# Rework of the start-up phase: load order, split of the first weight chunk, first matmuls, PE warm-up and the first key/value scaling

A Trainium2 kernel in raw Bass, reviewed for correctness before it was run.

## The reference

~~~python
import jax, jax.numpy as jnp
from jax import lax
import numpy as np
D_MODEL = 1024
BATCH = 1
SEQ = 512
DEPTH = 2
N_MIXERS = 2
HEAD_DIM = 64
N_Q_HEADS = D_MODEL // HEAD_DIM
N_KV_HEADS = N_Q_HEADS // 4
GROUP = N_Q_HEADS // N_KV_HEADS
ROT_DIM = HEAD_DIM // 4
ROPE_THETA = 500000.0
WINDOW = 128
BLOCK = 128
IDX_HEADS = 8
IDX_DIM = 64
IDX_ROT_DIM = IDX_DIM // 4
TOPK_MAX = 256
D_FF = 4 * D_MODEL
EPS = 1e-6
N_A = (DEPTH + 1) // 2
N_B = DEPTH // 2
QD = N_Q_HEADS * HEAD_DIM
KVD = N_KV_HEADS * HEAD_DIM
A_IN = QD + 2 * KVD
B_SPLITS = [QD, QD + KVD, QD + 2 * KVD, QD + 2 * KVD + IDX_HEADS * IDX_DIM,
            QD + 2 * KVD + IDX_HEADS * IDX_DIM + IDX_DIM]
B_IN = B_SPLITS[-1] + IDX_HEADS
kernel_name = "hybrid_swa_sink_dsa_trunk"
def rmsnorm(x, g):
    xf = x.astype(jnp.float32)
    y = xf * lax.rsqrt(jnp.mean(xf * xf, axis=-1, keepdims=True) + EPS)
    return (y * g.astype(jnp.float32)).astype(x.dtype)
def partial_rope(x, pos, rot_dim):
    inv = ROPE_THETA ** (-jnp.arange(0, rot_dim, 2, dtype=jnp.float32) / rot_dim)
    ang = pos.astype(jnp.float32)[..., None] * inv
    cos = jnp.cos(ang)[:, :, None, :]
    sin = jnp.sin(ang)[:, :, None, :]
    half = rot_dim // 2
    x1 = x[..., :half].astype(jnp.float32)
    x2 = x[..., half:rot_dim].astype(jnp.float32)
    rot = jnp.concatenate([x1 * cos - x2 * sin, x2 * cos + x1 * sin], axis=-1)
    return jnp.concatenate([rot.astype(x.dtype), x[..., rot_dim:]], axis=-1)
def sliding_window_sink_attention(h, pos, w_in, w_out, sinks):
    B, S, _ = h.shape
    nb = S // BLOCK
    proj = h @ w_in
    q, k, v = jnp.split(proj, [QD, QD + KVD], axis=-1)
    q = partial_rope(q.reshape(B, S, N_Q_HEADS, HEAD_DIM), pos, ROT_DIM)
    k = partial_rope(k.reshape(B, S, N_KV_HEADS, HEAD_DIM), pos, ROT_DIM)
    qb = q.reshape(B, nb, BLOCK, N_KV_HEADS, GROUP, HEAD_DIM)
    kb = k.reshape(B, nb, BLOCK, N_KV_HEADS, HEAD_DIM)
    vb = v.reshape(B, nb, BLOCK, N_KV_HEADS, HEAD_DIM)
    def with_prev(t):
        prev = jnp.concatenate([jnp.zeros_like(t[:, :1]), t[:, :-1]], axis=1)
        return jnp.concatenate([prev, t], axis=2)
    kk, vv = with_prev(kb), with_prev(vb)
    scores = jnp.einsum('bnqhgd,bnkhd->bnhgqk', qb, kk).astype(jnp.float32) * (HEAD_DIM ** -0.5)
    r = jnp.arange(BLOCK)[:, None] + BLOCK
    c = jnp.arange(2 * BLOCK)[None, :]
    diff = r - c
    within = (diff >= 0) & (diff < WINDOW)
    blk = jnp.arange(nb)[:, None, None]
    valid = within[None] & ((blk > 0) | (c[None] >= BLOCK))
    scores = jnp.where(valid[None, :, None, None], scores, -jnp.inf)
    sink = sinks.astype(jnp.float32).reshape(1, 1, N_KV_HEADS, GROUP, 1, 1)
    m = jnp.maximum(jnp.max(scores, axis=-1, keepdims=True), sink)
    p = jnp.exp(scores - m)
    probs = p / (jnp.sum(p, axis=-1, keepdims=True) + jnp.exp(sink - m))
    out = jnp.einsum('bnhgqk,bnkhd->bnqhgd', probs.astype(vv.dtype), vv)
    return out.reshape(B, S, QD) @ w_out
def dsa_sparse_attention(h, pos, w_in, w_out):
    B, S, _ = h.shape
    nb = S // BLOCK
    n_sel = min(TOPK_MAX, S // 4)
    proj = h @ w_in
    q, k, v, qi, ki, wi = jnp.split(proj, B_SPLITS, axis=-1)
    q = partial_rope(q.reshape(B, S, N_Q_HEADS, HEAD_DIM), pos, ROT_DIM)
    k = partial_rope(k.reshape(B, S, N_KV_HEADS, HEAD_DIM), pos, ROT_DIM)
    v = v.reshape(B, S, N_KV_HEADS, HEAD_DIM)
    qi = partial_rope(qi.reshape(B, S, IDX_HEADS, IDX_DIM), pos, IDX_ROT_DIM)
    ki = partial_rope(ki.reshape(B, S, 1, IDX_DIM), pos, IDX_ROT_DIM)[:, :, 0]
    wi = wi * ((IDX_HEADS ** -0.5) * (IDX_DIM ** -0.5))
    qb = jnp.moveaxis(q.reshape(B, nb, BLOCK, N_KV_HEADS, GROUP, HEAD_DIM), 1, 0)
    qib = jnp.moveaxis(qi.reshape(B, nb, BLOCK, IDX_HEADS, IDX_DIM), 1, 0)
    wib = jnp.moveaxis(wi.reshape(B, nb, BLOCK, IDX_HEADS), 1, 0)
    key_pos = jnp.arange(S)
    def block(args):
        q_blk, qi_blk, wi_blk, i = args
        t = i * BLOCK + jnp.arange(BLOCK)
        logits = jnp.einsum('bthd,bsd->bths', qi_blk, ki).astype(jnp.float32)
        score = jnp.einsum('bths,bth->bts', jax.nn.relu(logits), wi_blk.astype(jnp.float32))
        score = jnp.where(key_pos[None, None, :] <= t[None, :, None], score, -jnp.inf)
        _, idx = lax.top_k(score, n_sel)
        sel_ok = idx <= t[None, :, None]
        k_sel = jax.vmap(lambda kb_, ib_: kb_[ib_])(k, idx)
        v_sel = jax.vmap(lambda vb_, ib_: vb_[ib_])(v, idx)
        s = jnp.einsum('bthgd,btkhd->bhgtk', q_blk, k_sel).astype(jnp.float32) * (HEAD_DIM ** -0.5)
        s = jnp.where(sel_ok[:, None, None], s, -jnp.inf)
        pr = jax.nn.softmax(s, axis=-1)
        return jnp.einsum('bhgtk,btkhd->bthgd', pr.astype(v_sel.dtype), v_sel)
    outs = lax.map(block, (qb, qib, wib, jnp.arange(nb)))
    out = jnp.moveaxis(outs, 0, 1).reshape(B, S, QD)
    return out @ w_out
def squared_relu_mlp(h, w_up, w_down):
    a = jax.nn.relu(h @ w_up)
    return (a * a) @ w_down
def setup_inputs(seed: int = 0) -> dict:
    key = jax.random.key(seed)
    ks = jax.random.split(key, 10)
    f32 = jnp.float32
    x = jax.random.normal(ks[0], (BATCH, SEQ, D_MODEL), f32)
    positions = jnp.broadcast_to(jnp.arange(SEQ, dtype=jnp.int32)[None, :], (BATCH, SEQ))
    norm_gains = 1.0 + 0.05 * jax.random.normal(ks[1], (DEPTH, 4, D_MODEL), f32)
    w_mlp_up = jax.random.normal(ks[2], (DEPTH, D_MODEL, D_FF), f32) * D_MODEL ** -0.5
    w_mlp_down = jax.random.normal(ks[3], (DEPTH, D_FF, D_MODEL), f32) * D_FF ** -0.5
    a_w_in = jax.random.normal(ks[4], (N_A, D_MODEL, A_IN), f32) * D_MODEL ** -0.5
    a_w_out = jax.random.normal(ks[5], (N_A, QD, D_MODEL), f32) * QD ** -0.5
    a_sinks = 0.5 * jax.random.normal(ks[6], (N_A, N_Q_HEADS), f32)
    b_w_in = jax.random.normal(ks[7], (N_B, D_MODEL, B_IN), f32) * D_MODEL ** -0.5
    b_w_out = jax.random.normal(ks[8], (N_B, QD, D_MODEL), f32) * QD ** -0.5
    return {"x": x, "positions": positions, "norm_gains": norm_gains,
            "w_mlp_up": w_mlp_up, "w_mlp_down": w_mlp_down,
            "a_w_in": a_w_in, "a_w_out": a_w_out, "a_sinks": a_sinks,
            "b_w_in": b_w_in, "b_w_out": b_w_out}
def reference(x, positions, norm_gains, w_mlp_up, w_mlp_down, a_w_in, a_w_out, a_sinks, b_w_in, b_w_out):
    ia = 0
    ib = 0
    for layer in range(DEPTH):
        g = norm_gains[layer]
        hn = rmsnorm(x, g[0])
        if layer % N_MIXERS == 0:
            mix = sliding_window_sink_attention(hn, positions, a_w_in[ia], a_w_out[ia], a_sinks[ia])
            ia += 1
        else:
            mix = dsa_sparse_attention(hn, positions, b_w_in[ib], b_w_out[ib])
            ib += 1
        x = x + rmsnorm(mix, g[1])
        hn = rmsnorm(x, g[2])
        x = x + rmsnorm(squared_relu_mlp(hn, w_mlp_up[layer], w_mlp_down[layer]), g[3])
    return x
_drawn_inputs = setup_inputs
def setup_inputs(seed=0):
    import zlib
    import numpy as np
    out = dict(_drawn_inputs(seed))
    spreads = {}
    factors = {'a_sinks': 2.935}
    for name, (base, spread) in spreads.items():
        noise = np.random.default_rng([zlib.crc32(name.encode()), seed]).standard_normal(out[name].shape)
        drawn = base * np.exp(spread * noise) if base else spread * noise
        out[name] = __import__('jax').numpy.asarray(drawn.astype(out[name].dtype))
    for name, factor in factors.items():
        out[name] = (out[name] * factor).astype(out[name].dtype)
    return out
~~~

## The kernel before

This version passed the check below.

Parts that the change does not touch are left out, as marked.

~~~python
import concourse.bass as bass
from concourse import mybir
from contextlib import ExitStack
P = 128
D, SEQ, DEPTH = 1024, 512, 2
NH, NKV, HD = 16, 4, 64
GROUP = NH // NKV
FF = 4 * D
IDX_HEADS, IDX_DIM = 8, 64
TOPK = min(256, SEQ // 4)
EPS = 1e-6
KT = D // P
NB = SEQ // P
QD, KVD = NH * HD, NKV * HD
SCALE = HD ** -0.5
IDX_SCALE = IDX_HEADS ** -0.5 * IDX_DIM ** -0.5
ROT, HALF_ROT = HD // 4, HD // 8
NEG = -1.0e30
TAKEN = -3.0e38
UNIT = 4 * 512
QUARTERS = 4
HID = FF // QUARTERS // P
UPS, PARTS, LAST = 4, 7, QUARTERS - 1
LAYER_TILES = 8 * QUARTERS + 8
KI_COLS = IDX_DIM + IDX_HEADS
PI = 3.141592653589793
TWO_PI_PARTS = (6.25, 0.033203125, 2 * PI - 6.25 - 0.033203125)
ROUND = 12582912.0
PI_IN = 3.1415925
TRIG_OPS = 11
HALF = SEQ // 2
HALVES = (slice(0, HALF), slice(HALF, SEQ))
EVERY = slice(0, SEQ)
U = {"in0": 0, "out0": 6, "mlp0": 10, "qi": 51, "ki": 53, "in1": 54, "out1": 60, "mlp1": 64}
FIRSTS = {"in0": 0, "out0": 3, "mlp0": 5, "qi": 15, "ki": 16, "in1": 16, "out1": 19, "mlp1": 21}
PRODUCTS = (("A11", "B11"), ("S1", "T1"), ("S2", "T2"), ("S4", "B22"), ("A12", "B21"), ("S3", "T3"), ("A22", "T4"))
A_PLACE = (0, 1, 2, 3, 0, 1, 2)
S_ORDER = (("S1", 0), ("S2", 0), ("S1", 1), ("S2", 1), ("S4", 0), ("S4", 1))
T_ORDERED = ("T1", "T2", "T4")
PHASE = (("part", 0), ("up", 0), ("part", 1), ("up", 1), ("part", 2), ("up", 2), ("part", 3), ("part", 4), ("up", 3), ("part", 5),
# ... lines 41 to 57 left out
B_PLACE = {"B12": 0, "T1": 1, "B21": 0, "T4": 0, "B11": 1, "T2": 1, "B22": 2, "T3": 3}
DOWN_PLACE = (2, 1, 3, 0)
# ... lines 60 to 79 left out
RAW = raw_loads()
PAIRS = (((0, 0), (0, 1), (0, 2), (1, 0), (1, 1), (1, 2), (0, 3), (1, 3)),
         ((0, 0), (1, 0), (0, 1), (1, 1), (0, 2), (1, 2), (0, 3), (1, 3)))
TURNS = 16
PT_PLACES = 8
PROB_PLACES = 3
# ... lines 86 to 90 left out
PT_AT = [0]
# ... lines 92 to 96 left out
FILL_IN = (12, 20)
FILL = ({-1: (0, 1), 0: (2, 3), 1: (4,), 2: (5,), 3: (6,), 4: (7,), 5: (8,), 6: (9,), 7: (10,), 8: (11,),
# ... lines 99 to 101 left out
Q_TURN = ({-1: ((1, 0), (1, 1)), 1: ((1, 2),), 2: ((1, 3),), 4: ((2, 0),), 5: ((2, 1),), 8: ((2, 2),), 9: ((2, 3),)},
          {-1: ((2, 0),), 0: ((2, 1),), 4: ((2, 2),), 5: ((2, 3),)})
H_TURN = ({13: (0,), 15: (1,)}, {11: (0,), 15: (1,)})
SPLITS = ({-1: (4,), 1: (5,), 6: (6,), 8: (7,), 9: (8,), 10: (9,)}, {1: (60,), 4: (61,), 5: (62,), 6: (63,)})
NEXT_SLOT = (5, 6, 7)
COPIES_FIRST = (7,)
POOL_UNITS = (60, 61, 62, 63)
FILL_OUT = (12, 4)
def in_step(layer, s):
    return s // 8, (s % 4) // 2, 2 * ((s % 8) // 4) + s % 2
def q_no(layer, c, j):
    return 4 * (c - 1) + j if not layer else 7 + 4 * c + j
def d_no(layer, what, a, j):
    if not layer:
        return 4 * a + j if what == "in" else 12 + 2 * j + a
# ... lines 117 to 137 left out
T_ORDER = (t_order(0), t_order(1))
def t_bank(layer, use):
    return 2 + 4 * layer + T_ORDER[layer].index(use) % 2
def d_bank(layer, d):
    if not layer and d in (2, 3):
        return s_bank(0, d - 2)
# ... lines 144 to 154 left out
def down_bank(layer, c, j):
    return ((j if c else j + 4) + 4 * layer) % 8
def blk(j):
    return slice(j * P, (j + 1) * P)
def hybrid_trunk(nc, x, x_turned, positions, gains, gains_turned, w_up, w_down, a_in, a_out, sinks, b_in, b_out, consts, out):
    f32, f32r, i32 = mybir.dt.float32, mybir.dt.float32r, mybir.dt.int32
    ALU, ACT = mybir.AluOpType, mybir.ActivationFunctionType
    ctx = ExitStack()
    with ctx:
# ... lines 164 to 174 left out
        def sem(name):
            return ctx.enter_context(nc.semaphore(name))
        X = sb("X", [NB, D])
# ... lines 178 to 211 left out
        G = sb("G", [D])
# ... lines 213 to 225 left out
        banks = [ctx.enter_context(nc.psum_tensor(f"bank{i}", [P, 512], f32)) for i in range(8)]
# ... lines 227 to 229 left out
        xs, xs_eps, rs_x = small[:, 12:16], small[:, 16:20], small[:, 20:24]
        msx, msx_sq, msx_eps = small[:, 24:28], small[:, 28:32], small[:, 32:36]
        sq = small[:, 36:44].rearrange("p (j c) -> p j c", j=NB)
        sq_sum, rs_y = small[:, 44:48], small[:, 52:56]
        sink, neg_sink = small[:, 64:80], small[:, 80:96]
        neg_max, row_sum, inv_sum = (small[:, c:c + 12].rearrange("p (s r) -> p s r", s=3) for c in (96, 112, 128))
        x_in = [sem(f"x_in{j}") for j in range(NB)]
        xt_in = [sem(f"xt_in{k}") for k in range(KT)]
        const_in, pos_in, sink_in, gains_in, post_gain_in = (sem("const_in"), sem("pos_in"), sem("sink_in"), sem("gains_in"),
                                                            sem("post_gain_in"))
        w_in = [sem(f"w_in{n}") for n in range(5)]
        w_hi_done, w_lo_done, first_half_done = sem("w_hi_done"), sem("w_lo_done"), sem("first_half_done")
        start_in, start_hi_done, start_lo_done = [sem(f"start_in{n}") for n in range(8)], sem("start_hi_done"), sem("start_lo_done")
        out_lo_done = sem("out_lo_done")
        setup_v, setup_g, trig_v, trig = sem("setup_v"), sem("setup_g"), sem("trig_v"), sem("trig")
        h_t, h_hi, h_lo = sem("h_t"), sem("h_hi"), sem("h_lo")
        xs_done, xs_added, rs_x_done = sem("xs_done"), sem("xs_added"), sem("rs_x_done")
        d_done, kv_out, q_out, y_out = sem("d_done"), sem("kv_out"), sem("q_out"), sem("y_out")
        rope_v, k_roped, q_roped = sem("rope_v"), sem("k_roped"), sem("q_roped")
        k_t, k_hi_done, k_lo_done = sem("k_t"), sem("k_hi_done"), sem("k_lo_done")
        q_t, q_hi_done, q_lo_done = sem("q_t"), sem("q_hi_done"), sem("q_lo_done")
        ki_out, ki_tok_t, ki_tok_out, ki_roped, ki_twice_done = (sem("ki_out"), sem("ki_tok_t"), sem("ki_tok_out"),
                                                                 sem("ki_roped"), sem("ki_twice_done"))
        ki_t, ki_hi_done, ki_lo_done, wi_done = sem("ki_t"), sem("ki_hi_done"), sem("ki_lo_done"), sem("wi_done")
        idx_ready, idx_relu, idx_acc, top_v = sem("idx_ready"), sem("idx_relu"), sem("idx_acc"), sem("top_v")
# ... lines 255 to 268 left out
        block = ctx.enter_context(nc.Block())
        def gain(layer, n, k):
            c = (layer * 4 + n) * KT + k
            return gT[:, c:c + 1]
        def in_reg(layer):
            return regions[layer]
        def q_reg(layer):
            return regions[1 - layer]
        def stage_of(u):
            return max((name for name in U if U[name] <= u), key=lambda name: U[name])
        def w_place(u):
            name = stage_of(u)
            n = u - U[name]
# ... lines 282 to 400 left out
        def y_of(j, c):
            return acc[:, ((0, 3) if j < 2 else (2, 1))[c], j % 2, :]
        def halves(w):
            return (t.rearrange("p (k n) -> p k n", k=4) for t in w)
        def width(layer, i):
            return len(key_blocks(layer, i)) * P
        NORMS = {1: (0, 1), 2: (0, 3), 3: (1, 1), 4: (1, 3)}
# ... lines 408 to 420 left out
        def _(sp):
# ... lines 422 to 429 left out
            def plain(w, row, col):
                v = w[row:row + 512, col:col + 512].rearrange("(k p) n -> p k n", p=P)
                return lambda a: v[64 * a:64 * a + 64]
            def load_in(layer, n):
                w = b_in if layer else a_in
                c, h = n // 2, n % 2
# ... lines 436 to 444 left out
            def load_gain(norm):
# ... lines 446 to 449 left out
                v = gains[r0:r0 + KT, :].rearrange("(o k) p -> o (k p)", o=1)
                sp.dma_start(G[:], v.broadcast_to([P, D])).then_inc(post_gain_in, 16)
            def load_mlp(layer):
                u0 = U[f"mlp{layer}"]
# ... lines 454 to 491 left out
                        fetch_down(n, "B12")
                    else:
                        fetch(down_unit(layer, 0), down_source(n, 0, 0))
                        sp.wait_ge(*t_of(layer, q, "T4", 1))
                        fetch(down_unit(layer, 1), down_source(n, 1, 0))
                        sp.wait_ge(b_lo_done, part_no(layer, q, 5, 1))
                        fetch(down_unit(layer, 2), down_source(n, 0, 1))
                        sp.wait_ge(b_lo_done, part_no(layer, q, 6, 1))
                        fetch(down_unit(layer, 3), down_source(n, 1, 1))
            for k in range(KT):
                rows = slice(P * k, P * k + P)
                sp.dma_start(xt[:, k, :], x_turned[rows, :]).then_inc(xt_in[k], 16)
                sp.dma_start(w_raw[:, k // 4, 512 * (k % 4):512 * (k % 4) + 512], a_in[rows, QD:QD + 512]).then_inc(start_in[k], 16)
            for j in range(NB):
                sp.dma_start(X[:, j, :], x[blk(j), :]).then_inc(x_in[j], 16)
            for n in range(2, 6):
                load_in(0, n)
            load_gain(1)
            load_out(0)
            load_mlp(0)
            sp.wait_ge(*low_of(U["qi"] - 3))
            fetch(U["qi"], plain(b_in, 0, QD + 2 * KVD))
            sp.wait_ge(*low_of(U["qi"] - 1))
            fetch(U["qi"] + 1, plain(b_in, 512, QD + 2 * KVD))
            u = U["ki"]
            dst = w_raw[:, 1, 0:KT * KI_COLS].rearrange("p (k n) -> p k n", k=KT)
            c0 = QD + 2 * KVD + IDX_HEADS * IDX_DIM
            src = b_in[:, c0:c0 + KI_COLS].rearrange("(k p) n -> p k n", p=P)
            sp.wait_ge(*low_of(u - 2))
# ... lines 521 to 529 left out
            for j in range(NB):
                for c in range(2):
                    sp.wait_ge(x_new, 24 + 2 * j + c + 1)
                    sp.dma_start(out[blk(j), 512 * c:512 * c + 512], X[:, j, 512 * c:512 * c + 512]).then_inc(out_in, 16)
            sp.wait_ge(out_in, 16 * 2 * NB)
        @block.gpsimd
        def _(pool):
# ... lines 537 to 551 left out
            def rope(v, cos_b, sin_b, h, done):
# ... lines 553 to 558 left out
                roped.append((done, ropes[done]))
                nc.gpsimd.tensor_tensor(t, v, cos_b, ALU.mult).then_inc(rope_v, 1)
                nc.gpsimd.tensor_tensor(u[:, :, 0:HALF_ROT], v[:, :, HALF_ROT:ROT], sin_b[:, :, 0:HALF_ROT], ALU.mult).then_inc(rope_v, 1)
                nc.gpsimd.tensor_tensor(u[:, :, HALF_ROT:ROT], v[:, :, 0:HALF_ROT], sin_b[:, :, HALF_ROT:ROT], ALU.mult).then_inc(rope_v, 1)
                n_rope[0] += 1
                pool.wait_ge(rope_v, 3 * n_rope[0])
# ... lines 565 to 579 left out
            def normed(layer, n):
                N = 16 * layer + n
                W = width(layer, turn(layer, n)[1])
                pool.wait_ge(inv_done, N + 1)
                for c in range(4):
                    v = probs[:, N % 3, c, 0:W]
                    nc.gpsimd.tensor_tensor(v, v, inv_sum[:, N % 3, c:c + 1].to_broadcast([P, W]), ALU.mult).then_inc(p_done, 1)
            def gained(norm, j, c):
                v = y_of(j, c)
                pool.wait_ge(post_gain_in, 16 * norm)
                if c == 0:
                    pool.wait_ge(sq_done, 8 * (norm - 1) + j + 1)
                    nc.gpsimd.tensor_tensor(v, v, G[:, 0:512], ALU.mult).then_inc(yg_done, 1)
                else:
                    pool.wait_ge(tile_out, LAYER_TILES * (norm // 2) - 4 + j + 1)
                    if j >= 2:
                        pool.wait_ge(x_new, 8 * (norm - 1) + 2 * (j - 2) + 2)
                    nc.gpsimd.tensor_tensor(yg[:, j % 2, :], v, G[:, 512:1024], ALU.mult).then_inc(yg_done, 1)
            def split_low(u):
                w_h, w_l = (t.rearrange("p (k n) -> p k n", k=4) for t in w_place(u))
# ... lines 600 to 607 left out
            def put_sinks(n):
                p, i, rh = turn(0, n)
                W = width(0, i)
                if n >= 3:
                    pool.wait_ge(pt_ready, PT_AT[n - 2])
                elif n == 0:
                    pool.wait_ge(setup_v, 3)
                    pool.wait_ge(h_lo, 8)
                hs = neg_sink[:, 8 * p:8 * p + 8].rearrange("p (a r) -> p a r", a=2)[:, :, 2 * rh:2 * rh + 2]
                nc.gpsimd.tensor_copy(probs[:, n % 3, :, W:W + 1].rearrange("p (a r) o -> p a (r o)", a=2), hs).then_inc(sink_put, 1)
            def x_squares(layer):
                pool.wait_ge(xs_done, 8 * layer + 8)
                nc.gpsimd.tensor_tensor(msx, xs, eps4, ALU.add).then_inc(msx_v, 1)
                pool.wait_ge(msx_v, 3 * layer + 1)
                nc.gpsimd.tensor_tensor(msx_sq, msx, msx, ALU.mult).then_inc(msx_v, 1)
                pool.wait_ge(msx_v, 3 * layer + 2)
                nc.gpsimd.tensor_tensor(msx_eps, msx_sq, eps4, ALU.mult).then_inc(msx_v, 1)
            for layer in range(DEPTH):
                norm = 2 * layer + 1
# ... lines 627 to 671 left out
                rstd_y(norm, 2)
                rstd_y(norm, 3)
                x_squares(layer)
            for j in range(NB):
                gained(4, j, 0)
            for j in range(NB):
                if j < 3:
                    gained(4, j, 1)
                rstd_y(4, j)
        @block.scalar
        def _(act):
            act.dma_start(gT[:], gains_turned).then_inc(gains_in, 16)
            act.dma_start(pos_i[:], positions).then_inc(pos_in, 16)
            act.dma_start(ident[:], consts).then_inc(const_in, 16)
            act.dma_start(sink, sinks.broadcast_to([P, NH])).then_inc(sink_in, 16)
            def start_high(k):
                act.wait_ge(xt_in[k], 16)
                nc.scalar.activation(in_reg(0)[0][:, k, :], xt[:, k, :], ACT.Copy).then_inc(h_hi, 1)
            def start_split(u, ks):
                for k in ks:
                    cs = slice(512 * k, 512 * k + 512)
                    act.wait_ge(start_in[4 * u + k], 16)
                    nc.scalar.activation(w_hi[:, u, cs], w_raw[:, u, cs], ACT.Copy, scale=gain(0, 0, 4 * u + k)).then_inc(start_hi_done, 1)
            def split(u):
                whole = raw(RAW[u][0])
                name, n = stage_of(u), u - U[stage_of(u)]
                layer = 1 if u >= U["qi"] else 0
                w_h = w_place(u)[0]
                act.wait_ge(*loaded(u))
                if name[:3] == "mlp" and n < 2:
# ... lines 702 to 716 left out
            def high(norm, j):
                layer = norm // 2
                for h in range(2):
                    act.wait_ge(h_t, h_no(norm, j, h) - 7)
                    bank = banks[t_bank(layer, ("h", norm, j, h))]
                    nc.scalar.activation(h_place(h_reg(norm)[0], j, h), bank[:].rearrange("p (k n) -> p k n", k=4),
                                         ACT.Copy).then_inc(h_hi, 1)
            squares = {"x": 0, "y": 0}
            waste_free = []
            def x_square(norm, j):
# ... lines 727 to 732 left out
                else:
                    act.wait_ge(x_in[j], 16)
                if norm % 2:
                    act.wait_ge(rs_x_done, 2 * norm + 2)
# ... lines 737 to 740 left out
            def y_square(norm, j, c):
# ... lines 742 to 749 left out
                else:
                    act.wait_ge(tile_out, LAYER_TILES * (norm // 2) - 8 + 4 * c + j + 1)
                    v = y_of(j, c)
                nc.scalar.activation(waste[:, 0:512], v, ACT.Square, scale=1.0 / 32, accum_out=sq[:, j, c:c + 1]).then_inc(sq_done, 1)
            def kv_scaled(layer, j):
                d = d_no(layer, "in", 0, j)
                act.wait_ge(d_done, d + 1)
                act.wait_ge(rs_x_done, 4 * layer + j + 1)
                nc.scalar.activation(kvs[:, j, :], banks[d_bank(layer, d)][:], ACT.Copy, scale=rs_x[:, j:j + 1]).then_inc(kv_out, 1)
            def q_scaled(layer, c, j):
                qn = q_no(layer, c, j)
# ... lines 761 to 779 left out
            def relued(X_):
                W = (X_ // 8 + 2) * P
# ... lines 782 to 785 left out
            def expo(layer, n, c):
                N = 16 * layer + n
                W = width(layer, turn(layer, n)[1])
# ... lines 789 to 865 left out
            def b_high(layer, q, i, a):
# ... lines 867 to 872 left out
                act.wait_ge(*row_free(u, 2 * a + 1))
                nc.scalar.activation(half_of(w_hi[:, u % 2, :], a), b_of(name, a), ACT.Copy).then_inc(b_hi_done, 1)
            def up_split(layer, q, n, ks):
                u = up_unit(layer, q, n)
                act.wait_ge(*loaded(u))
                for k in ks:
                    cs = slice(512 * k, 512 * k + 512)
                    act.wait_ge(*row_free(u, k))
                    nc.scalar.activation(w_hi[:, u % 2, cs], raw(4)[:, cs], ACT.Copy,
                                         scale=gain(layer, 2, 4 * (n % 2) + k)).then_inc(up_hi_done, 1)
            def hid_high(layer, f):
                act.wait_ge(tile_out, tile_no(layer, LAST, f) + 1)
# ... lines 885 to 940 left out
                split(down_unit(layer, 0))
                for f in range(4, 8):
                    hid_high(layer, f)
                for n in range(1, 4):
                    split(down_unit(layer, n))
                if not layer:
                    act.wait_ge(acc_v, PARTS)
                    split(U["qi"])
                for j in range(NB):
                    y_square(norm, j, 0)
            for k in range(KT):
                start_high(k)
                if k == 0:
                    act.wait_ge(gains_in, 16)
                start_split(k // 4, (k % 4,))
            x_square(0, 0)
            x_square(0, 1)
            act.wait_ge(trig_v, TRIG_OPS)
            nc.scalar.activation(sin_t[:, :, 0:HALF_ROT], ang[:], ACT.Sin, scale=-1.0).then_inc(trig, 1)
            nc.scalar.activation(sin_t[:, :, HALF_ROT:ROT], ang[:], ACT.Sin).then_inc(trig, 1)
            nc.scalar.activation(cos_arg[:], ang[:], ACT.Abs).then_inc(trig, 1)
            act.wait_ge(trig, 3)
            act.wait_ge(setup_v, 2)
            nc.scalar.activation(cos_t[:, :, 0:HALF_ROT], cos_arg[:], ACT.Sin, bias=half_pi, scale=-1.0).then_inc(trig, 1)
            nc.scalar.activation(cos_t[:, :, HALF_ROT:ROT], cos_arg[:], ACT.Sin, bias=half_pi, scale=-1.0).then_inc(trig, 1)
            x_square(0, 2)
            x_square(0, 3)
            split(2)
            for j in range(NB):
                kv_scaled(0, j)
            split(3)
            k_high(0, 0)
            k_high(0, 1)
            q_scaled(0, 1, 0)
            k_high(0, 2)
            q_scaled(0, 1, 1)
            k_high(0, 3)
            attention(0)
            split(10)
            y_square(1, 3, 0)
            split(11)
# ... lines 982 to 1005 left out
            q_high(1, 9)
            act.wait_ge(d_done, d_no(1, "ki", 0, 0) + 1)
            nc.scalar.activation(ki_raw[0:KI_COLS, :], banks[d_bank(1, d_no(1, "ki", 0, 0))][0:KI_COLS, :], ACT.Copy).then_inc(ki_out, 1)
            split(55)
            q_scaled(1, 0, 3)
# ... lines 1011 to 1059 left out
            mlp(1)
            for j in range(NB):
                y_square(4, j, 1)
        @block.vector
        def _(dve):
            def start_low(k):
                hi, lo = (t[:, k, :] for t in in_reg(0))
                dve.wait_ge(h_hi, k + 1)
                nc.vector.tensor_tensor(lo, xt[:, k, :], hi.bitcast(f32), ALU.subtract).then_inc(h_lo, 1)
            def start_split(u, ks):
                for k in ks:
                    cs = slice(512 * k, 512 * k + 512)
                    dve.wait_ge(start_hi_done, 4 * u + k + 1)
                    nc.vector.scalar_tensor_tensor(out=w_lo[:, u, cs], in0=w_raw[:, u, cs], scalar=gain(0, 0, 4 * u + k),
                                                   in1=w_hi[:, u, cs].bitcast(f32), op0=ALU.mult, op1=ALU.subtract).then_inc(start_lo_done, 1)
            def split(u, ks=(0, 1, 2, 3)):
                whole = raw(RAW[u][0])
                name, n = stage_of(u), u - U[stage_of(u)]
                layer = 1 if u >= U["qi"] else 0
                w_h, w_l = w_place(u)
                dve.wait_ge(w_hi_done, hi_no(u))
                if name[:3] == "out" or name[:3] == "mlp" and mlp_role(layer, u)[0] == "down":
                    last = nc.vector.tensor_tensor(w_l, whole, w_h.bitcast(f32), ALU.subtract)
                elif name == "ki":
                    for k in range(KT):
                        cs = slice(k * KI_COLS, (k + 1) * KI_COLS)
                        last = nc.vector.scalar_tensor_tensor(out=w_l[:, cs], in0=whole[:, cs], scalar=gain(1, 0, k),
# ... lines 1087 to 1095 left out
            def low(norm, j):
                layer = norm // 2
                for h in range(2):
                    dve.wait_ge(h_hi, h_no(norm, j, h) + 1)
                    hi, lo = h_reg(norm)
                    bank = banks[t_bank(layer, ("h", norm, j, h))]
                    nc.vector.tensor_tensor(h_place(lo, j, h), bank[:].rearrange("p (k n) -> p k n", k=4),
                                            h_place(hi, j, h).bitcast(f32), ALU.subtract).then_inc(h_lo, 1)
            def k_low(layer, j):
                dve.wait_ge(k_hi_done, 4 * layer + j + 1)
                nc.vector.tensor_tensor(k_lo[:, :, blk(j)], banks[t_bank(layer, ("k", 4 * layer + j))][:, 0:256].rearrange(
                    "p (a n) -> p a n", a=2), k_hi[:, :, blk(j)].bitcast(f32), ALU.subtract).then_inc(k_lo_done, 1)
            def q_low(layer, qn):
                dve.wait_ge(q_hi_done, qn + 1)
# ... lines 1110 to 1112 left out
            def out_gained(layer, j, c):
# ... lines 1114 to 1119 left out
                nc.vector.tensor_tensor(yb[:, j % 2, cs], banks[d_bank(layer, d_no(layer, "out", c, j))][:], G[:, cs],
                                        ALU.mult).then_inc(y_out, 1)
            def last_gained():
                dve.wait_ge(tile_out, 2 * LAYER_TILES)
                dve.wait_ge(x_new, 28)
                nc.vector.tensor_tensor(yg[:, 1, :], y_of(3, 1), G[:, 512:1024], ALU.mult).then_inc(yg_last_done, 1)
            def mean_square(norm, j):
                js = slice(j, j + 1)
# ... lines 1128 to 1149 left out
            def masked(layer, n, es):
                N = 16 * layer + n
                p, i, rh = turn(layer, n)
                W = width(layer, i)
# ... lines 1154 to 1165 left out
            def inverse(layer, n):
                N = 16 * layer + n
# ... lines 1168 to 1248 left out
            def top_mask(b):
                v = score[:, b - 1, 0:(b + 1) * P]
                nc.vector.tensor_scalar(v, v, TAKEN / 2, NEG, ALU.is_gt, ALU.mult).then_inc(top_v, 1)
                top_n[0] += 1
                top_wait()
            def accumulate(X_):
                b, h = X_ // 8 + 1, X_ % 8
                W = (b + 1) * P
# ... lines 1257 to 1262 left out
                if h == 0:
                    nc.vector.tensor_scalar(v, relu[:, X_ % 2, 0:W], wi[:, b, h:h + 1], None, ALU.mult).then_inc(idx_acc, 1)
                else:
                    nc.vector.scalar_tensor_tensor(out=v, in0=relu[:, X_ % 2, 0:W], scalar=wi[:, b, h:h + 1], in1=v,
                                                   op0=ALU.mult, op1=ALU.add).then_inc(idx_acc, 1)
            def causal(b):
                dve.wait_ge(idx_acc, 8 * b)
# ... lines 1270 to 1273 left out
            def squared(layer, q, t):
# ... lines 1275 to 1279 left out
                if q == 0 and t < 4:
                    m = 2 * (t % 2)
                    nc.vector.tensor_tensor(hid_a[:, m:m + 2, t // 2, :], tmp[:, t % 2, :].rearrange("p (a n) -> p a n", a=2),
                                            bank[:].rearrange("p (a n) -> p a n", a=2), ALU.mult).then_inc(tile_out, 1)
                else:
                    nc.vector.tensor_tensor(hid_tile(t), tmp[:, t % 2, :], bank[:], ALU.mult).then_inc(tile_out, 1)
            def a_low(layer, q, i, a):
                hi, lo = (v[:, 2 * a:2 * a + 2, :] for v in hid[layer][A_PLACE[i]])
                dve.wait_ge(a_hi_done, part_no(layer, q, i, a))
                nc.vector.tensor_tensor(lo, a_of(PRODUCTS[i][0], a), hi.bitcast(f32), ALU.subtract).then_inc(a_lo_done, 1)
            def b_low(layer, q, i, a):
                u = part_unit(layer, q, i)
                dve.wait_ge(b_hi_done, part_no(layer, q, i, a))
                nc.vector.tensor_tensor(half_of(w_lo[:, u % 2, :], a), b_of(PRODUCTS[i][1], a),
                                        half_of(w_hi[:, u % 2, :], a).bitcast(f32), ALU.subtract).then_inc(b_lo_done, 1)
            def hidden_sum(layer, q, name, a):
                if name == "S1":
# ... lines 1297 to 1365 left out
            def hid_low(layer, f):
                hi, lo = hid_parts(layer, f)
                dve.wait_ge(hid_hi_done, 8 * layer + f + 1)
                nc.vector.tensor_tensor(lo, hid_tile(f), hi.bitcast(f32), ALU.subtract).then_inc(hid_lo_done, 1)
            def down(layer, c, j):
                v = y_of(j, c)
# ... lines 1372 to 1482 left out
                    low(2, 0)
                    down(0, 1, 2)
                    low(2, 1)
                    mean_square(2, 2)
                    split(U["qi"] + 1, (2, 3))
                    x_update(2, 2)
                    down(0, 1, 3)
                    mean_square(2, 3)
                    low(2, 2)
                    x_update(2, 3)
                    split(U["ki"])
                    low(2, 3)
            nc.vector.memset(half_pi, PI / 2).then_inc(setup_v, 1)
            nc.vector.memset(ceiling, -NEG).then_inc(setup_v, 1)
            for k in range(KT):
                start_low(k)
                if k == 0:
                    dve.wait_ge(gains_in, 16)
                start_split(k // 4, (k % 4,))
            n = [0]
            def link(ins):
                ins.then_inc(trig_v, 1)
                n[0] += 1
                dve.wait_ge(trig_v, n[0])
            dve.wait_ge(const_in, 16)
            dve.wait_ge(pos_in, 16)
            link(nc.vector.tensor_copy(pos_f[:], pos_i[:]))
            for j in range(NB):
                link(nc.vector.tensor_scalar(ang[:, j, :], inv_freq, pos_f[:, j:j + 1], None, ALU.mult))
            link(nc.vector.tensor_scalar(turns[:], ang[:], 1.0 / (2 * PI), ROUND, ALU.mult, ALU.add))
            link(nc.vector.tensor_scalar(turns[:], turns[:], -ROUND, None, ALU.add))
            for c in TWO_PI_PARTS:
                link(nc.vector.scalar_tensor_tensor(out=ang[:], in0=turns[:], scalar=-c, in1=ang[:], op0=ALU.mult, op1=ALU.add))
            link(nc.vector.tensor_scalar(ang[:], ang[:], PI_IN, -PI_IN, ALU.min, ALU.max))
            assert n[0] == TRIG_OPS
            dve.wait_ge(sink_in, 16)
            nc.vector.tensor_scalar(neg_sink, sink, -1.0, None, ALU.mult).then_inc(setup_v, 1)
            split(2)
            split(3)
# ... lines 1522 to 1536 left out
            nc.vector.tensor_tensor(ki_tok[:], banks[t_bank(1, ("ki_tok",))][:, 0:NB * KI_COLS].rearrange("p (j c) -> p j c", j=NB),
                                    rs_x.unsqueeze(2).broadcast_to([P, NB, KI_COLS]), ALU.mult).then_inc(ki_tok_out, 1)
            dve.wait_ge(ki_tok_out, 1)
            nc.vector.tensor_scalar(wi[:], ki_tok[:, :, IDX_DIM:KI_COLS], IDX_SCALE, None, ALU.mult).then_inc(wi_done, 1)
            split(55)
            dve.wait_ge(ki_roped, 1)
            nc.vector.tensor_copy(ki_twice[:].rearrange("p j (a c) -> p j a c", a=2),
                                  ki_tok[:, :, 0:IDX_DIM].unsqueeze(2).broadcast_to([P, NB, 2, IDX_DIM])).then_inc(ki_twice_done, 1)
            dve.wait_ge(ki_hi_done, 1)
            nc.vector.tensor_tensor(ki_lo[:], banks[t_bank(1, ("ki_back",))][:], ki_hi[:].bitcast(f32), ALU.subtract).then_inc(ki_lo_done, 1)
# ... lines 1547 to 1604 left out
        def _(pe):
            t_use = [[], []]
            def t_free(layer, use):
# ... lines 1608 to 1611 left out
                if n >= 2:
                    old = order[n - 2]
                    if old[0] == "h":
                        pe.wait_ge(h_lo, h_no(*old[1:]) + 1)
                    elif old[0] == "k":
                        pe.wait_ge(k_lo_done, old[1] + 1)
# ... lines 1618 to 1649 left out
            def three(bank, whi, wlo, xhi, xlo, start, stop):
                nc.tensor.matmul(bank, whi, xhi, start=start, stop=False)
                nc.tensor.matmul(bank, wlo, xhi, start=False, stop=False)
                return nc.tensor.matmul(bank, whi, xlo, start=False, stop=stop)
            def dense(u, h, layer, d, xs_, j, ks=(0, 1, 2, 3)):
                hi, lo = halves(w_place(u))
                bank = banks[d_bank(layer, d)] if h or ks[0] else d_free(layer, d)
                for k in ks:
                    xh, xl = xs_[0][:, 4 * h + k, blk(j)], xs_[1][:, 4 * h + k, blk(j)]
                    nc.tensor.matmul(bank[:], xh, hi[:, k, :], start=h == 0 and k == 0, stop=False)
                    nc.tensor.matmul(bank[:], xh, lo[:, k, :], start=False, stop=False)
                    ins = nc.tensor.matmul(bank[:], xl, hi[:, k, :], start=False, stop=h == 1 and k == 3)
                return ins
            def start_work():
                for k in range(KT):
                    u = k // 4
                    hi, lo = halves(w_place(u))
                    pe.wait_ge(h_lo, k + 1)
                    pe.wait_ge(start_lo_done, k + 1)
                    for j in range(NB):
                        bank = banks[d_bank(0, d_no(0, "in", 0, j))]
                        xh, xl = (t[:, k, blk(j)] for t in in_reg(0))
                        nc.tensor.matmul(bank[:], xh, hi[:, k % 4, :], start=k == 0, stop=False)
                        nc.tensor.matmul(bank[:], xh, lo[:, k % 4, :], start=False, stop=False)
                        ins = nc.tensor.matmul(bank[:], xl, hi[:, k % 4, :], start=False, stop=k == KT - 1)
                        if k == KT - 1:
                            ins.then_inc(d_done, 1)
                    if k == 3:
                        ins.then_inc(first_half_done, 1)
            def in_work(layer, s, ks=(0, 1, 2, 3)):
                c, h, j = in_step(layer, s)
                u = U[f"in{layer}"] + 2 * c + h
                if j == 0 and ks[0] == 0:
                    pe.wait_ge(*low_of(u))
                if c == 0:
                    pe.wait_ge(h_lo, h_no(2 * layer, j, h) + 1)
                ins = dense(u, h, layer, d_no(layer, "in", c, j), in_reg(layer), j, ks)
                if ks[-1] < 3:
# ... lines 1688 to 1692 left out
            def qi_work(j, h):
                u = U["qi"] + h
                if j == 1:
                    pe.wait_ge(*low_of(u))
                pe.wait_ge(h_lo, h_no(2, j, h) + 1)
                ins = dense(u, h, 1, d_no(1, "qi", 0, j), in_reg(1), j)
                if h:
# ... lines 1700 to 1702 left out
            def ki_work():
                u, d = U["ki"], d_no(1, "ki", 0, 0)
                hi, lo = (t[:, 0:KT * KI_COLS].rearrange("p (k n) -> p k n", k=KT) for t in w_place(u))
                pe.wait_ge(*low_of(u))
                pe.wait_ge(h_lo, h_no(2, 3, 1) + 1)
                bank = d_free(1, d)[0:KI_COLS, :]
                xh, xl = in_reg(1)
# ... lines 1710 to 1764 left out
            def index(first):
                b = first // 8 + 1
                W = (b + 1) * P
# ... lines 1768 to 1783 left out
            def scores(layer, n, rr):
                N = 16 * layer + n
# ... lines 1786 to 1806 left out
            def transposes(layer, n, c):
                N = 16 * layer + n
                K = PT_AT[N] + c
# ... lines 1810 to 1815 left out
            def weighted(layer, n, c):
                N = 16 * layer + n
                p, i, rh = turn(layer, n)
                kbs = key_blocks(layer, i)
                K = PT_AT[N] + c
# ... lines 1821 to 1891 left out
            def mlp(layer):
# ... lines 1893 to 1895 left out
                def up_half(h, half):
# ... lines 1897 to 1899 left out
                    if half == 0:
                        pe.wait_ge(*low_of(u))
                    pe.wait_ge(h_lo, h_no(norm, 2 * half + 1, h) + 1)
                    for n, (k, m) in enumerate((k, m) for k in range(4) for m in range(4)):
                        t = 2 * half + m // 2
# ... lines 1905 to 1913 left out
                def up(q, n):
# ... lines 1915 to 1920 left out
                    for k, m in order:
# ... lines 1922 to 1924 left out
                        if h == 0 and k == 0:
                            if q == 0:
                                if m == 0:
                                    pe.wait_ge(y_out, 8 * layer + 8)
                                    pe.wait_ge(pt_out, PT_AT[16 * layer + 16])
                                    pe.wait_ge(h_lo, h_no(norm, 3, 1) + 1)
                            else:
                                pe.wait_ge(tile_out, (tile_no(layer, 0, m) if (q, g) == (1, 0) else tile_no(layer, q, t - 4)) + 1)
# ... lines 1933 to 2003 left out
                    down(1, h, j)
                if layer:
                    down(1, 1, 2)
                    down(1, 0, 3)
                    down(1, 1, 3)
                else:
                    down(1, 0, 3)
                    new_x(2, 0)
                    down(1, 1, 2)
                    down(1, 1, 3, (0, 1))
                    new_x(2, 1)
                    down(1, 1, 3, (2, 3))
            start_work()
            pe.wait_ge(const_in, 16)
            for s in range(8, 12):
                in_work(0, s)
                keys_turned(0, s - 8)
            attention(0)
            out_tail(0)
            mlp(0)
            qi_work(1, 0)
            new_x(2, 2)
            qi_work(1, 1)
            qi_work(2, 0)
            new_x(2, 3)
# ... lines 2029 to 2078 left out
def kernel(x, positions, norm_gains, w_mlp_up, w_mlp_down, a_w_in, a_w_out, a_sinks, b_w_in, b_w_out):
# ... lines 2080 to 2092 left out
    ):
        a = np.ascontiguousarray(a).reshape(shape)
        arrays[f"in_{name}"] = a
        args.append(nc.dram_tensor(f"in_{name}", a.shape, mybir.dt.from_np(a.dtype), kind="ExternalInput").ap())
    out = nc.dram_tensor("out", (SEQ, D), mybir.dt.float32, kind="ExternalOutput").ap()
# ... lines 2098 to 2101 left out
~~~

## The change

The change shortens the head of the kernel. The first two weight chunks are loaded from the scalar queue, constants that are needed later are loaded after the first chunks, and unit 2 is fetched before the last two rows of x. The vector engine makes the high part of the first weight chunk itself, and the PE starts on high-by-high products before the low parts exist. A few matmuls on a zeroed scratch tile run first to wake the PE clock, and the scalar engine scales the first key/value block before its last square.

~~~diff
--- before.py
+++ after.py
@@ -238,8 +238,9 @@
         const_in, pos_in, sink_in, gains_in, post_gain_in = (sem("const_in"), sem("pos_in"), sem("sink_in"), sem("gains_in"),
                                                             sem("post_gain_in"))
         w_in = [sem(f"w_in{n}") for n in range(5)]
         w_hi_done, w_lo_done, first_half_done = sem("w_hi_done"), sem("w_lo_done"), sem("first_half_done")
+        first_w_hi, warm_set, warm_done = sem("first_w_hi"), sem("warm_set"), sem("warm_done")
         start_in, start_hi_done, start_lo_done = [sem(f"start_in{n}") for n in range(8)], sem("start_hi_done"), sem("start_lo_done")
         out_lo_done = sem("out_lo_done")
         setup_v, setup_g, trig_v, trig = sem("setup_v"), sem("setup_g"), sem("trig_v"), sem("trig")
         h_t, h_hi, h_lo = sem("h_t"), sem("h_hi"), sem("h_lo")
@@ -500,12 +501,16 @@
                         fetch(down_unit(layer, 3), down_source(n, 1, 1))
             for k in range(KT):
                 rows = slice(P * k, P * k + P)
                 sp.dma_start(xt[:, k, :], x_turned[rows, :]).then_inc(xt_in[k], 16)
-                sp.dma_start(w_raw[:, k // 4, 512 * (k % 4):512 * (k % 4) + 512], a_in[rows, QD:QD + 512]).then_inc(start_in[k], 16)
-            for j in range(NB):
+                if k >= 2:
+                    sp.dma_start(w_raw[:, k // 4, 512 * (k % 4):512 * (k % 4) + 512], a_in[rows, QD:QD + 512]).then_inc(start_in[k], 16)
+            for j in range(2):
                 sp.dma_start(X[:, j, :], x[blk(j), :]).then_inc(x_in[j], 16)
-            for n in range(2, 6):
+            load_in(0, 2)
+            for j in range(2, NB):
+                sp.dma_start(X[:, j, :], x[blk(j), :]).then_inc(x_in[j], 16)
+            for n in range(3, 6):
                 load_in(0, n)
             load_gain(1)
             load_out(0)
             load_mlp(0)
@@ -680,11 +685,10 @@
                 rstd_y(4, j)
         @block.scalar
         def _(act):
             act.dma_start(gT[:], gains_turned).then_inc(gains_in, 16)
-            act.dma_start(pos_i[:], positions).then_inc(pos_in, 16)
-            act.dma_start(ident[:], consts).then_inc(const_in, 16)
-            act.dma_start(sink, sinks.broadcast_to([P, NH])).then_inc(sink_in, 16)
+            for k in range(2):
+                act.dma_start(w_raw[:, 0, 512 * k:512 * k + 512], a_in[P * k:P * k + P, QD:QD + 512]).then_inc(start_in[k], 16)
             def start_high(k):
                 act.wait_ge(xt_in[k], 16)
                 nc.scalar.activation(in_reg(0)[0][:, k, :], xt[:, k, :], ACT.Copy).then_inc(h_hi, 1)
             def start_split(u, ks):
@@ -949,11 +953,17 @@
                 for j in range(NB):
                     y_square(norm, j, 0)
             for k in range(KT):
                 start_high(k)
-                if k == 0:
+                if k == 1:
                     act.wait_ge(gains_in, 16)
-                start_split(k // 4, (k % 4,))
+                if k:
+                    start_split(k // 4, (k % 4,))
+                if k == 2:
+                    act.dma_start(pos_i[:], positions).then_inc(pos_in, 16)
+                    act.dma_start(ident[:], consts).then_inc(const_in, 16)
+                    act.dma_start(sink, sinks.broadcast_to([P, NH])).then_inc(sink_in, 16)
+            act.wait_ge(warm_done, 1)
             x_square(0, 0)
             x_square(0, 1)
             act.wait_ge(trig_v, TRIG_OPS)
             nc.scalar.activation(sin_t[:, :, 0:HALF_ROT], ang[:], ACT.Sin, scale=-1.0).then_inc(trig, 1)
@@ -962,12 +972,13 @@
             act.wait_ge(trig, 3)
             act.wait_ge(setup_v, 2)
             nc.scalar.activation(cos_t[:, :, 0:HALF_ROT], cos_arg[:], ACT.Sin, bias=half_pi, scale=-1.0).then_inc(trig, 1)
             nc.scalar.activation(cos_t[:, :, HALF_ROT:ROT], cos_arg[:], ACT.Sin, bias=half_pi, scale=-1.0).then_inc(trig, 1)
+            split(2)
             x_square(0, 2)
+            kv_scaled(0, 0)
             x_square(0, 3)
-            split(2)
-            for j in range(NB):
+            for j in range(1, NB):
                 kv_scaled(0, j)
             split(3)
             k_high(0, 0)
             k_high(0, 1)
@@ -1068,9 +1079,12 @@
                 nc.vector.tensor_tensor(lo, xt[:, k, :], hi.bitcast(f32), ALU.subtract).then_inc(h_lo, 1)
             def start_split(u, ks):
                 for k in ks:
                     cs = slice(512 * k, 512 * k + 512)
-                    dve.wait_ge(start_hi_done, 4 * u + k + 1)
+                    if u or k:
+                        dve.wait_ge(start_hi_done, 4 * u + k)
+                    else:
+                        dve.wait_ge(first_w_hi, 1)
                     nc.vector.scalar_tensor_tensor(out=w_lo[:, u, cs], in0=w_raw[:, u, cs], scalar=gain(0, 0, 4 * u + k),
                                                    in1=w_hi[:, u, cs].bitcast(f32), op0=ALU.mult, op1=ALU.subtract).then_inc(start_lo_done, 1)
             def split(u, ks=(0, 1, 2, 3)):
                 whole = raw(RAW[u][0])
@@ -1491,14 +1505,18 @@
                     low(2, 2)
                     x_update(2, 3)
                     split(U["ki"])
                     low(2, 3)
+            nc.vector.memset(waste[:, 0:256], 0.0).then_inc(warm_set, 1)
             nc.vector.memset(half_pi, PI / 2).then_inc(setup_v, 1)
             nc.vector.memset(ceiling, -NEG).then_inc(setup_v, 1)
-            for k in range(KT):
+            dve.wait_ge(gains_in, 16)
+            dve.wait_ge(start_in[0], 16)
+            nc.vector.tensor_scalar(w_hi[:, 0, 0:512], w_raw[:, 0, 0:512], gain(0, 0, 0), None, ALU.mult).then_inc(first_w_hi, 1)
+            start_split(0, (0,))
+            start_low(0)
+            for k in range(1, KT):
                 start_low(k)
-                if k == 0:
-                    dve.wait_ge(gains_in, 16)
                 start_split(k // 4, (k % 4,))
             n = [0]
             def link(ins):
                 ins.then_inc(trig_v, 1)
@@ -1659,18 +1677,36 @@
                     nc.tensor.matmul(bank[:], xh, hi[:, k, :], start=h == 0 and k == 0, stop=False)
                     nc.tensor.matmul(bank[:], xh, lo[:, k, :], start=False, stop=False)
                     ins = nc.tensor.matmul(bank[:], xl, hi[:, k, :], start=False, stop=h == 1 and k == 3)
                 return ins
+            def warm_up():
+                pe.wait_ge(warm_set, 1)
+                for k in range(7):
+                    ins = nc.tensor.matmul(banks[7][:, 0:128], waste[:, 0:128], waste[:, 128:256], start=True, stop=True)
+                ins.then_inc(warm_done, 1)
             def start_work():
-                for k in range(KT):
+                hi, lo = halves(w_place(0))
+                xh, xl = in_reg(0)
+                into = [banks[d_bank(0, d_no(0, "in", 0, j))] for j in range(NB)]
+                pe.wait_ge(h_hi, 1)
+                pe.wait_ge(first_w_hi, 1)
+                for j in range(NB):
+                    nc.tensor.matmul(into[j][:], xh[:, 0, blk(j)], hi[:, 0, :], start=True, stop=False)
+                pe.wait_ge(start_lo_done, 1)
+                for j in range(NB):
+                    nc.tensor.matmul(into[j][:], xh[:, 0, blk(j)], lo[:, 0, :], start=False, stop=False)
+                pe.wait_ge(h_lo, 1)
+                for j in range(NB):
+                    nc.tensor.matmul(into[j][:], xl[:, 0, blk(j)], hi[:, 0, :], start=False, stop=False)
+                for k in range(1, KT):
                     u = k // 4
                     hi, lo = halves(w_place(u))
                     pe.wait_ge(h_lo, k + 1)
                     pe.wait_ge(start_lo_done, k + 1)
                     for j in range(NB):
                         bank = banks[d_bank(0, d_no(0, "in", 0, j))]
                         xh, xl = (t[:, k, blk(j)] for t in in_reg(0))
-                        nc.tensor.matmul(bank[:], xh, hi[:, k % 4, :], start=k == 0, stop=False)
+                        nc.tensor.matmul(bank[:], xh, hi[:, k % 4, :], start=False, stop=False)
                         nc.tensor.matmul(bank[:], xh, lo[:, k % 4, :], start=False, stop=False)
                         ins = nc.tensor.matmul(bank[:], xl, hi[:, k % 4, :], start=False, stop=k == KT - 1)
                         if k == KT - 1:
                             ins.then_inc(d_done, 1)
@@ -2012,8 +2048,9 @@
                     down(1, 1, 2)
                     down(1, 1, 3, (0, 1))
                     new_x(2, 1)
                     down(1, 1, 3, (2, 3))
+            warm_up()
             start_work()
             pe.wait_ge(const_in, 16)
             for s in range(8, 12):
                 in_work(0, s)
~~~

## The check

The check is the build for the chip, then a run in the instruction-level simulator with its race detector on. The run must end, and the outputs must be finite and agree with the reference within bounds. The ways it can end:

A. it passes
B. a data race: two accesses to the same memory (SBUF, PSUM or DRAM) that nothing orders, a PSUM bank conflict among them
C. a semaphore race: a wait that different increments can meet, or an increment or clear that is not ordered with a wait and can change what the wait sees
D. deadlock or hang: instructions wait on each other for ever, whether the build finds the cycle, the simulator stops, or the run times out
E. NaN or inf turns up in an output or on the way
F. wrong values: finite, but they differ from the reference by more than the check allows
G. a read of memory that was never written or still holds another tile's data, or an access out of bounds
H. the build refuses the kernel: no space, an operand or instruction that the hardware rules do not allow, or a check of the builder such as low-precision accumulation
I. the chip stops the program with an error

## The review, before the run

**Counts on `start_hi_done`.** The scalar engine now skips chunk 0 (`if k: start_split(...)`), so chunk K (1 to 7) gives the K-th increment and the total is 7. The vector engine waits `start_hi_done, 4 * u + k`, which is exactly K. Chunk 0 waits `first_w_hi, 1`. An unshown wait for 8 would hang, but the natural gate for reusing slots is `start_lo_done`, which still reaches 8.

**First weight chunk.** The vector engine waits `gains_in` and `start_in[0]`, writes `w_hi[:, 0, 0:512]`, then waits on its own `first_w_hi` before `start_split` reads it back. The PE waits for `first_w_hi` before reading `hi`. Later reuse of this slot goes through `first_half_done`. That increment follows PE waits on `first_w_hi` and on `start_lo_done` up to 4, so the new writer and the old readers are all covered. `w_raw` chunk 0 is freed through `start_lo_done`, behind the `start_in[0]` wait.

**First products.** `xh` at k = 0 is guarded by `h_hi, 1`, `lo` by `start_lo_done, 1` and `xl` by `h_lo, 1`. Reversing `start_low(0)` and `start_split(0, (0,))` on the vector engine closes no cycle, since the scalar engine's start loop waits only on DMAs. Each of the four `into` banks gets one `start=True`, and all later matmuls there use `start=False`. The `stop` and `d_done` at k = 7 are unchanged.

**Warm-up.** `waste[:, 0:256]` is memset before `warm_set`, and the matmuls read exactly columns 0:256, so no unwritten bytes are read. The next writer of `waste` is `x_square(0, 0)`, behind `act.wait_ge(warm_done, 1)`, and that also orders it after the memset. The earlier version wrote `waste` at the first square with only `x_in` visible as a guard, so nothing live at start-up should share it. The output is 128 columns of bank 7. No other engine uses PSUM before the first `d_done`, and the next PE group there follows in PE order. By the Trainium skill's page "PSUM — Partial Sum Buffer", a first-matmul flag clears the whole bank's written bits on the 32-partition quadrants that the matmul writes, and overwrites, so the zeros cannot leak into a group that begins with `start=True`.

**Loads.** Each `start_in[k]` still gets one 16. `pos_in`, `const_in` and `sink_in` are issued after k = 2 on a queue that does not wait for the vector engine, so the trig chain is fed. Moving `load_in(0, 2)` ahead of `X[2]` and `X[3]` keeps the unit order, hence the `w_in` counts. Any slot wait inside it could only depend on the start phase, which needs neither X row.

**Scalar order.** `split(2)` needs unit 2 loaded. That does not depend on later scalar work. The order among splits and among squares is unchanged, so `hi_no` and `xs_done` hold.

**Least trusted place.** `kv_scaled(0, 0)` now precedes `x_square(0, 3)`, and it waits `rs_x_done, 4 * layer + j + 1`, here 1. If the layer-0 reciprocal roots were made in one four-wide step after `xs_done` reached 4, the scalar engine would wait for a value that needs its own next instruction.

The producer is not shown. It cannot sit after the vector engine's `split(3)`, because scalar `split(3)` already followed every `kv_scaled`. It is probably on the pool engine. The wait by j, four increments per layer (`rs_x_done, 2 * norm + 2`) and the vector engine's per-column `mean_square(norm, j)` all point to one step per j. Then `rs_x_done` reaches 1 after the first square and nothing blocks.

**Numerics.** The vector engine already writes low parts into the split tiles, and w_lo is taken against the actual w_hi. The triple product therefore keeps its accuracy.

**Build.** There are three more semaphores, a plain `tensor_scalar` with a [P, 1] scalar, and a matmul of 128 by 128 in one bank.

Chances: A 0.85, B 0.03, C 0.01, D 0.06, E 0.01, F 0.02, G 0.01, H 0.01, I 0.00.

Forecast: A.

## The result

The version passed the check. It also gave the right result on a Trainium2 chip.

## Which parts matter

Each of these was run through the same check:

- the change without its part at lines 504 to 686 (from `sp.dma_start(w_raw[:, k // 4, 512 * (k % 4):512 * (k % 4) + 512], a_in`) of the kernel before: failed with a data race ("RaceCondition: Single-core race (core 0) / WRITE(pos_i_124) without proper synchronization with prior op WRITE(pos_i_124) that updates pos_in to 16, but this WRITE only waited on pos_in >= 0. Both are SDMA packets (numbered per (queue, engine) ring, over the whole run, in the order their producers registered them): prior is packets on HWDGE queue of Activation (qActDynamicHW) engines 0,1,2,3,4,5,6,7,8,9,10,11,12,13,14,15 (#1 on engine 0); current is packets on HWDGE queue of Activation (qActDynamicHW) engines 0,1,2,3,4,5,6,7,8,9,10,11,12,13,14,15 (#4 on ")
- the change without its part at lines 953 to 969 (from `if k == 0:`) of the kernel before: failed with a data race ("RaceCondition: Single-core race (core 0) / WRITE(w_hi_79) without proper synchronization with prior op WRITE(w_hi_79) which is DVE instruction #4, but this WRITE is only synchronized with DVE instructions through #0. / Prior Instruction I-3167 : DVE TensorScalarPtr wait:S[start_in0]>=16 out=[dt.float32r@w_hi_79_set:[[4096, 128], [1, 512]]] in=[dt.float32@w_raw_78_set:[[4096, 128], [1, 512]], dt.float32@gT_118_set:[[64, 128], [1, 1]]] op0=AluOpType.mult reverse0=False op1=AluOpType.bypass reverse1=False apply_transpose=False is_tensor_scalar_addr=False is")

## Why

**One writer for chunk 0 of the weights.** The vector engine now makes the high part itself: `nc.vector.tensor_scalar(w_hi[:, 0, 0:512], w_raw[:, 0, 0:512], gain(0, 0, 0), None, ALU.mult).then_inc(first_w_hi, 1)`. It first waits for `gains_in` and `start_in[0]`. The scalar engine gives the chunk up with `if k:` before `start_split`.

The run without lines 953 to 969 restores the scalar engine's chunk 0 and fails with a race between two writes of `w_hi`. The earlier write is "DVE instruction #4". The message prints it as a DVE TensorScalarPtr that waits for `start_in0` and reads `w_raw` and `gT`, and three memsets come before that place in code order, so it is the new `tensor_scalar`. The message is cut before it names the second engine, but the restored scalar `start_split` for chunk 0 fits it.

**Counts.** Scalar chunks 1 to 7 raise `start_hi_done` to 7, and chunk K gives the K-th increment. The vector engine waits `4 * u + k`, which equals K, and uses `first_w_hi` for chunk 0. Keeping the old `4 * u + k + 1` would have made chunk 7 wait for 8, a hang (not run). `start_lo_done` still counts to 8, because the vector engine does all eight low parts.

**Constants are moved, not copied.** The loads of `pos_i`, `ident` and `sink` leave the head of the scalar queue and appear under `if k == 2:`. The run without lines 504 to 686 keeps both copies. The scalar queue is then `gT`, `pos_i`, `ident`, `sink`, `pos_i`, counted from 0, and the tool reports packet #4 against #1 on `pos_i` with a wait of only `pos_in >= 0`. The new place closes no cycle: up to there the scalar engine waits only on `xt_in`, `start_in` and `gains_in`, which are all DMAs.

**First products.** The PE waits `h_hi, 1` and `first_w_hi, 1` for high by high, `start_lo_done, 1` for the low weight part, and `h_lo, 1` for the low part of x. In `start_work` each of the four banks receives one `start=True`, and every later matmul of that sum uses `start=False`. A second `start=True` at k = 1 would have overwritten the chunk 0 sums, by the Trainium skill's "PSUM — Partial Sum Buffer" (not run).

**Warm-up.** The chain is the memset of `waste[:, 0:256]`, then `warm_set`, the PE reads, `warm_done`, and the scalar engine's `act.wait_ge(warm_done, 1)` ahead of `x_square(0, 0)`. Without that wait, the square could write `waste` under the PE's reads, if it writes there as `y_square` does (its own write is in lines left out). The second run removed this wait too, together with the loads under `if k == 2:` and the new scalar order, but the `w_hi` race was reported first, so the wait alone is not run. As far as the lines shown go, the next writer of bank 7 is the PE again, in program order; the bank map is in lines left out. The passing run shows that no zeros leak into a sum in a way that matters.

**Scalar order.** `kv_scaled(0, 0)` stands before `x_square(0, 3)` and waits `rs_x_done` for 1 and its `d_done`. The producer of `rs_x_done` is in lines left out. The pass shows that it does not need the fourth square for its first increment. Had it needed all four, the scalar engine would have waited for something that depends on its own next instruction. Likewise, `split(2)` ahead of `x_square(0, 2)` agrees with the sync queue, where `load_in(0, 2)` now precedes `X[2]`.

**Not settled.** Neither partial run isolates the warm-up, the `kv_scaled` move, the move of `load_in(0, 2)` or the changed wait values. Each partial run stops at the first race. For these places the pass of the whole version and its right result on a chip are the only evidence, joined with the lines shown.

## On a chip

The version also gave the right result on a Trainium2 chip. Neither result shows whether seven matmuls on zeros wake the PE clock: by the Trainium skill's "TensorE: Matmul & The Clock Gate", the clock follows a free-running activity window of about 3.4 µs, and no timing is shown.

## The review in hindsight

The forecast was right. The deciding steps were the count "chunk K (1 to 7) gives the K-th increment and the total is 7", matched to the vector engine's wait of `4 * u + k`, and the closing of the warm-up chain through `warm_done`. The doubt about `kv_scaled(0, 0)` was answered from the per-j wait values, and that answer was borne out. "It is probably on the pool engine" remains a guess that no run confirms, and the argument did not need it.

There is one gap of coverage. The review noted that the scalar engine skips chunk 0 and checked the counts, but it never stated the rule that both partial runs hit: each moved write must vanish from its old place. It did not say that `w_hi[:, 0, 0:512]` would have two unordered writers if the scalar engine kept chunk 0, nor that `pos_i` would be written twice if the old loads stayed. Both can be read from the diff, where the removed lines pair with the added ones.

## What to carry to other kernels

When work moves from one engine or queue position to another, check that the old writer is gone as well as that the new one is guarded; in the runs here, keeping both gave an unordered double write each time. Then recount the semaphore the old writer used to raise, recheck every wait on it, lower those that counted a vanished increment, and see that a wait which relied on the moved work now has another guard. When the first product of a PSUM sum that has its bank to itself is pulled out of a loop, see that the first matmul issued for that sum carries the start flag and that no later one of the sum does.
